# A change to a kernel

A Trainium2 kernel in raw Bass. Each change is traced through the code before it is run; then its result is given, and at the end why.

## The inputs

From the reference program:

~~~python
D_MODEL = 1024
BATCH = 1
SEQ = 512
DEPTH = 2
GRID_W = 64
CTX_LEN = 256
EPS = 1e-6
CONV_K = 3
DN_HEADS = 4
DN_DK = 128
DN_DV = 128
DN_DIRS = 2
DN_CHUNK = 64
ATT_HEADS = 8
ATT_KV_HEADS = 2
ATT_HD = 64
ATT_GROUPS = ATT_HEADS // ATT_KV_HEADS
Q_BLOCK = 128
ROPE_THETA = 10000.0
ROPE_AXIS_DIM = ATT_HD // 2
SC_DIM = D_MODEL
D_FF = 2816
N_EVEN = (DEPTH + 1) // 2
N_ODD = DEPTH // 2
DN_K_W = DN_HEADS * DN_DK
DN_V_W = DN_HEADS * DN_DV
DN_SCAL_W = DN_DIRS * DN_HEADS
ATT_Q_W = ATT_HEADS * ATT_HD
ATT_KV_W = ATT_KV_HEADS * ATT_HD
OFF_DN_K = 0
OFF_DN_V = OFF_DN_K + DN_K_W
OFF_DN_ALPHA = OFF_DN_V + DN_V_W
OFF_DN_BETA = OFF_DN_ALPHA + DN_SCAL_W
OFF_ATT_K = OFF_DN_BETA + DN_SCAL_W
OFF_ATT_V = OFF_ATT_K + ATT_KV_W
KV_COLS = OFF_ATT_V + ATT_KV_W
QO_DN_Q = 0
QO_DN_G = QO_DN_Q + DN_K_W
QO_ATT_Q = QO_DN_G + DN_V_W
Q_COLS = QO_ATT_Q + ATT_Q_W
PROJ_COLS = KV_COLS + Q_COLS
MIX_W = DN_V_W + ATT_Q_W
kernel_name = 'hybrid_deltanet_gqa_shortconv_dit_trunk'
~~~

The reference program's inputs, by name, type and shape:

~~~text
x: float32 [1, 512, 1024]
c: float32 [1, 1024]
ctx: float32 [1, 256, 1024]
c_ctx: float32 [1024]
mod_w: float32 [2, 1024, 6144]
mod_b: float32 [2, 6144]
norm_mix_pre: float32 [2, 1024]
norm_mix_post: float32 [2, 1024]
norm_ffn_pre: float32 [2, 1024]
norm_ffn_post: float32 [2, 1024]
hyb_w_in: float32 [1, 1024, 2832]
hyb_w_out: float32 [1, 1024, 1024]
dn_conv_w: float32 [1, 3, 1536]
dn_a_log: float32 [1, 2, 4]
dn_dt_bias: float32 [1, 2, 4]
dn_out_norm: float32 [1, 128]
att_q_norm: float32 [1, 64]
att_k_norm: float32 [1, 64]
sc_w_in: float32 [1, 1024, 3072]
sc_conv_w: float32 [1, 3, 1024]
sc_w_out: float32 [1, 1024, 1024]
ffn_w_up: float32 [2, 1024, 5632]
ffn_conv_w: float32 [2, 3, 2816]
ffn_w_down: float32 [2, 2816, 1024]
~~~

## The kernel

This version passes the check below. Parts that the changes do not touch are left out, as marked.

~~~python
import numpy as np
from contextlib import ExitStack
import concourse.bass as bass
from concourse import mybir
F32 = mybir.dt.float32
F32R = mybir.dt.float32r
ALU = mybir.AluOpType
ACT = mybir.ActivationFunctionType
AX = mybir.AxisListType
P = 128
D_MODEL, SEQ, CTX = 1024, 512, 256
ALL = CTX + SEQ
# ... lines 13 to 16 left out
HEADS, DK = 4, 128
DIRS = 2
A_HEADS, A_KV, HD = 8, 2, 64
GRID_W, ROPE_THETA = 64, 10000.0
NT = ALL // P
NTC = CTX // P
NL = NT - NTC
# ... lines 24 to 41 left out
def hybrid_trunk(nc, A, out):
    ctx = ExitStack()
    with ctx:
# ... lines 45 to 53 left out
        def view(tile, pat, **k):
            return tile[:, :].rearrange(pat, **k)
# ... lines 56 to 73 left out
        def region(name, cols, at, dt=F32):
            return place(name, cols, dt, R + int(at * K))
# ... lines 76 to 91 left out
        mraw_a = [place(f"mod_raw_a{i}", 16 * P, F32, a0) for i, a0 in
                  enumerate([ring_at + KC * UW * 4 * j for j in range(2, 6)] + [R + j * K for j in (32, 40, 96, 104)])]
# ... lines 94 to 96 left out
        mraw_e = [view(place(f"mod_raw_e{i}", KC * UW, F32, a0), "p (k n) -> p k n", n=UW)
                  for i, a0 in enumerate((tmp_at, R + 73 * K))]
# ... lines 99 to 106 left out
        kT = view(region("kT", HEADS * ALL, 0), "p (h t) -> p h t", t=ALL)
        qT = view(region("qT", HEADS * SEQ, 12), "p (h t) -> p h t", t=SEQ)
        vT = view(region("vT", HEADS * ALL, 20), "p (h t) -> p h t", t=ALL)
        gT = view(region("gT", HEADS * SEQ, 32), "p (h t) -> p h t", t=SEQ)
        aq = view(region("aq", HEADS * SEQ, 40), "p (h t) -> p h t", t=SEQ)
        ak = region("ak", ALL, 48)
        av = region("av", ALL, 51)
        ab = region("ab", ALL, 54)
        nsm = region("item_dev", 96, 57)
        sqt = [region(f"sqt{i}", ALL, 63 + 3 * i) for i in range(2)]
# ... lines 117 to 120 left out
        S = [view(region(f"S{d}", HEADS * P, 65 + 2 * d), "p (h t) -> p h t", t=P) for d in range(2)]
# ... lines 122 to 129 left out
        kd = [heads(region(f"dn_kd{d}", HEADS * P, a0)) for d, a0 in enumerate((55, 62))]
        XT = [[heads(region(f"dn_xt{d}{i}", HEADS * P, a0)) for i, a0 in enumerate(at)] for d, at in enumerate(((71, 73), (81,)))]
        X = [[heads(region(f"dn_x{d}{i}", HEADS * P, a0)) for i, a0 in enumerate(at)] for d, at in enumerate(((75,), (77, 79)))]
# ... lines 133 to 148 left out
        aq_lo = view(region("aq_lo", HEADS * SEQ, 96, F32R), "p (h t) -> p h t", t=SEQ)
        ak_hi = region("ak_hi", ALL, 104, F32R)
# ... lines 151 to 164 stand in the diff
        def bank(b, n=512, o=0):
            return PS[:, b * 512 + o:b * 512 + o + n]
        sems = {}
        def sem(name):
            if name not in sems:
                sems[name] = ctx.enter_context(nc.semaphore(name))
            return sems[name]
# ... lines 172 to 187 left out
        NPAIR, NITEM = HEADS, HEADS * NT
        VALUE_LAG = 2
        MIX_DONE = (3, 4, 5, 6, 1, 2, 7, 8)
        COLUMN_LAG = 4
        HALF = [slice(0, HD), slice(HD, 2 * HD)]
# ... lines 193 to 195 left out
        def mod_block(g, lag):
            i, odd = divmod(g - lag, 2)
# ... lines 198 to 203 stand in the diff
        def slot_of(j):
            if j < LATE:
# ... lines 206 to 241 left out
        C = lambda k, n=1: const[:, k:k + n, :].rearrange("p k n -> p (k n)")
        ident, ones = C(C_ID), C(C_ONE)
# ... lines 244 to 247 left out
        R1C, R2C, SXX, SU, SV = (dev[:, 2 * NL + NL * i:3 * NL + NL * i] for i in range(5))
# ... lines 249 to 261 left out
        def norm_sums(j, q):
            return bank(sum_bank(j, q), NL, NL * q)
        def bc(a, n):
            return a.unsqueeze(2).to_broadcast([a.shape[0], a.shape[1], n])
# ... lines 266 to 275 left out
        def conv_jobs(u):
            if u < 4 or u in (6, 7):
                kind, first = (kT, 0) if u < 2 else (vT, 4) if u < 4 else (qT, 8)
                for stream in ("ctx", "lat") if u < 4 else ("lat",):
                    for r in range(2):
                        hd = 2 * (u % 2) + r
                        cols = slice(0, SEQ) if u > 4 else slice(0, CTX) if stream == "ctx" else slice(CTX, ALL)
                        yield stream, r, kind[:, hd, cols], hyb_bank(u, stream, r), first + hd
        items = ([(kT[:, h, :], ALL) for h in range(HEADS)] + [(qT[:, h, :], SEQ) for h in range(HEADS)]
                 + [(aq[:, h, :], SEQ) for h in range(HEADS)] + [(ak[:, :], ALL)])
# ... lines 286 to 290 left out
        def item_col(e, j):
            return e * NT + j if e < 4 else 4 * NT + (e - 4) * NL + j if e < 8 else 4 * (NT + NL) + 2 * (NL * (e - 8) + j)
        item_cols = [slice(0, 4 * NT), slice(4 * NT, 4 * (NT + NL)), slice(4 * (NT + NL), 4 * (NT + NL) + 8 * NL + 2 * NT)]
        def att_part(l):
            if l < 4:
                return aq[:, l, :], item_col(8 + l, 0), vec[:, 0, V_QN:V_QN + 1]
            cols, j = ((slice(CTX, ALL), NTC), (slice(0, CTX), 0))[l - 4]
            return ak[:, cols], item_col(12, j), vec[:, 0, V_KN:V_KN + 1]
        def rope_tile(l):
            e = ROPE_ORDER[l]
            return aq[:, e, :] if e < 4 else ak[:, CTX:ALL]
# ... lines 302 to 307 left out
        def _(sp):
# ... lines 309 to 317 left out
            def mod_source(j):
                layer, part = divmod(8 + j, MODS // 2)
# ... lines 320 to 326 left out
            def load_mod_pair(j):
# ... lines 328 to 333 left out
                    sp.wait_ge(sem("Z"), 4 * NT)
                elif s == 5:
# ... lines 336 to 342 stand in the diff
            def raw_free(u):
                sp.wait_ge(sem("w_lo"), cnt(u - 1))
# ... lines 345 to 352 left out
            sp.dma_start(alog[:, 0:8], A["dn_a_log"][0].rearrange("d h -> (d h)").unsqueeze(0).to_broadcast([P, 8])).then_inc(sem("gate_in"), 16)
            sp.dma_start(alog[:, 8:16], A["dn_dt_bias"][0].rearrange("d h -> (d h)").unsqueeze(0).to_broadcast([P, 8])).then_inc(sem("gate_in"), 16)
            for u in range(2, 12):
# ... lines 356 to 369 left out
                else:
                    for r in range(2):
                        for a in range(2):
                            o, to = O_AQ + a * 4 * HD + (2 * (u - 10) + r) * HD, r * P + a * HD
                            sp.dma_start(rv[s][:, :, to:to + HD], w_in[:, :, o:o + HD]).then_inc(sem(f"w_raw{s}"), 16)
                for j in early_at(u - 2):
                    load_early(j)
            def load_wout(u):
# ... lines 378 to 381 left out
                for a in range(2):
                    part = w_out[512 + 256 * a:768 + 256 * a, cols]
                    sp.dma_start(rv[s][HD * a:HD * (a + 1), 4:8, :], part.rearrange("(t p) n -> p t n", p=HD)).then_inc(sem(f"w_raw{s}"), 16)
# ... lines 385 to 442 left out
            sp.wait_ge(sem("stored"), 16 * NL)
        @block.tensor
        def _(pe):
            mm, tr = nc.tensor.matmul, nc.tensor.transpose
# ... lines 447 to 464 left out
            def mod_column(b, m, acc):
                mm(bank(b, 1, m), acc, ones[:, 0:1], start=True, stop=True).then_inc(sem("mod_done"), 1)
# ... lines 467 to 499 left out
            tr(bank(6, 2 * KC, P), vrow[cr, 0, :], const[cr, C_ID, cr]).then_inc(sem("cT"), 1)
# ... lines 501 to 597 left out
            def att_rows(l):
# ... lines 599 to 601 left out
                for j in range(t.shape[1] // P):
                    for half in range(2):
                        c = c0 + 2 * j + half
                        i = mm(bank(6, P, j * P)[HD * half:HD * (half + 1)], nsm[:, c:c + 1].to_broadcast([P, HD]),
                               ident, start=True, stop=True)
# ... lines 607 to 690 left out
                    pe.wait_ge(sem("S"), k - 1)
# ... lines 692 to 743 left out
                pe.wait_ge(sem("S"), k - 1)
                gate_rows(k, 4 + k % 2).then_inc(sem("gc"), 1)
            def row_fill(p, j, f):
# ... lines 747 to 749 left out
                else:
                    pe.wait_ge(sem("mx"), maxima(n))
# ... lines 752 to 758 stand in the diff
                        m = mm(bank(2 + half, 384), q[r, p, qs], k[r, ks], start=i == 0, stop=i == 2)
                m.then_inc(sem("sc"), 1)
            def value_turns():
                pe.wait_ge(sem("XF"), 2 * NT)
                for n in range(NT):
                    i = tr(bank(n // 4, P, P * (n % 4)), av[:, n * P:(n + 1) * P], ident)
                i.then_inc(sem("V"), 1)
            def scores_turned(g):
# ... lines 767 to 773 stand in the diff
                    pe.wait_ge(sem("pexp"), g - 1)
                if n == 0:
                    pe.wait_ge(sem("dg"), p + 1)
                ks = slice(n * P, (n + 1) * P)
                for i, (k, q) in enumerate(((ak_hi, aq_hi), (ak_hi, aq_lo), (ak_lo, aq_hi))):
                    for half, r in enumerate(HALF):
                        mm(bank(b + half), k[r, ks], q[r, p, :], start=i == 0, stop=False)
# ... lines 781 to 811 stand in the diff
                mod_column(column_bank(j), column_at(j) + part, slot_tile(j)[:, 0, part * P:(part + 1) * P])
            def head_sums(h):
                pe.wait_ge(sem("osq"), 2 * h + 1)
                for j in range(NL):
                    i = mm(bank(2, 1, 448 + NL * h + j), osq[:, j * P:(j + 1) * P], ones[:, 0:1], start=True, stop=True)
                i.then_inc(sem("osq"), 1)
# ... lines 818 to 824 stand in the diff
                    i = tr(bank(3, P, j * P), odev[:, NL * h + j:NL * h + j + 1].to_broadcast([P, P]), ident)
                i.then_inc(sem("osd"), 1)
# ... lines 827 to 879 left out
            def warm(b, n):
                for i in range(n):
                    mm(bank(b), ident, const[:, C_ID:C_ID + 4, :].rearrange("p k n -> p (k n)"), start=True, stop=True)
            for j in range(2, NL):
                for f in range(2):
                    row_fill(0, j, f)
            for g in range(NITEM + VALUE_LAG):
                p, n = divmod(g, NT)
                fills = p + 1 < NPAIR and n < 4
                if g < NITEM:
# ... lines 890 to 896 left out
                    head_sums(g - 12)
                for j in columns:
# ... lines 899 to 906 stand in the diff
                    mod_part(j, 1)
# ... lines 908 to 918 stand in the diff
            slot = [0]
            def first_pair(b0, U, h_count, b_warm, lag=3):
# ... lines 921 to 940 left out
            def sum_of(src, j, q, first=False, last=False):
                for n in range(NL):
                    i = mm(bank(sum_bank(j, q), 1, NL * q + n), src[:, n * P:(n + 1) * P], ones[:, 0:1],
                           start=first and n == 0, stop=last and n == NL - 1)
# ... lines 945 to 976 left out
            def out_units(u0, j, when):
                b0 = out_base(j)
                for u in range(4):
# ... lines 980 to 982 left out
                    if u == 0:
                        if j:
                            pe.wait_ge(sem("scb"), KC - 2)
# ... lines 986 to 995 stand in the diff
                                hi, lo = tcol(r)(wh, k), tcol(r)(wl, k)
                                mm(bank(b0 + r), hi, mix_hi[:, k, :], start=k == 0, stop=False)
# ... lines 998 to 1002 left out
                    for r in range(2):
# ... lines 1004 to 1008 left out
                            mod_columns(range(SC0 + 3 * t - 6, min(SC0 + 3 * t, PAIRS)))
                        bank_free(j, t)
# ... lines 1011 to 1017 stand in the diff
                            i = last_tile(j, bank(b0 + t % 4), tcol(r), KC, mix_hi, mix_lo, s)
                        i.then_inc(sem("tile"), 1)
            def turn_tile(src, n_done):
# ... lines 1021 to 1023 left out
                for n in range(NL):
                    i = tr(bank(spare(3), P, n * P), src[:, n * P:(n + 1) * P], ident)
                i.then_inc(sem("tg"), 1)
            def turn_last(c):
                pe.wait_ge(sem("yev"), 3 * KC + c + 1)
                for n in range(NL):
                    i = tr(bank(spare(3) + 1 + n // 2, P, 2 * P * (n % 2) + P * (c - TURNED)), y[:, c, n * P:(n + 1) * P], ident)
# ... lines 1031 to 1127 left out
        def _(act):
            def split_hi(u, s):
                act.wait_ge(sem(f"w_raw{s}"), rawcount(u, s))
                act.wait_ge(sem("tile"), cnt(2 * u - 2))
                nc.scalar.activation(whi[s][:, :], raw[s][:, :], ACT.Copy).then_inc(sem("w_hi"), 1)
# ... lines 1133 to 1147 left out
            def mod_copy(n):
                act.wait_ge(sem("mod_a"), KC)
                nc.scalar.activation(mod_row[0:2, n * SEQ:(n + 1) * SEQ], bank(n)[0:2], ACT.Copy).then_inc(sem("mrow"), 1)
# ... lines 1151 to 1160 left out
            for half in range(2):
                act.dma_start(vrow[V_QN:V_QN + 1, 0, half * HD:(half + 1) * HD], A["att_q_norm"]).then_inc(sem("vec_in"), 16)
                act.dma_start(vrow[V_KN:V_KN + 1, 0, half * HD:(half + 1) * HD], A["att_k_norm"]).then_inc(sem("vec_in"), 16)
# ... lines 1164 to 1188 left out
            def group_sd(g):
                act.wait_ge(sem("nst"), ITEM_GROUPS[g][-1] + 1)
                nc.scalar.activation(nsm[:, item_cols[g]], bank(ITEM_BANK[g])[:, item_cols[g]], ACT.Sqrt,
                                     scale=1.0 / HD if g == 2 else 1.0, bias=eps[:, :]).then_inc(sem("nsd"), 1)
            dnw = lambda k, j: vec[:, 2, 12 * k + j:12 * k + j + 1]
            for u in range(U_WOUT):
# ... lines 1195 to 1198 left out
                for stream, r, dst, ps, j in jobs:
# ... lines 1200 to 1203 left out
                    nc.scalar.activation(dst, ps, ACT.Copy, scale=dnw(1, j)).then_inc(sem("cv1"), 1)
# ... lines 1205 to 1254 left out
            def gather(k):
# ... lines 1256 to 1258 left out
                for q in range(P // B32):
                    b = slice(B32 * q, B32 * (q + 1))
                    i = nc.scalar.activation(g[b, m0:m0 + HEADS, :], L[k][b, :, b], ACT.Copy)
                i.then_inc(sem("gat"), 1)
            def operand_hi(i):
                src, hi, _ = split_part(i)
                act.wait_ge(sem("rope"), i + 1)
                nc.scalar.activation(hi, src, ACT.Copy).then_inc(sem("qkh"), 1)
# ... lines 1267 to 1273 left out
            for s in range(NT):
                k = 2 * s
                act.wait_ge(sem("rp"), k + 2)
                nc.scalar.activation(flat(rvb[1]), bank(5), ACT.Copy).then_inc(sem("rv1"), 1)
                act.wait_ge(sem("vnp"), k + 1)
                nc.scalar.activation(flat(vnb[0]), bank(4), ACT.Copy).then_inc(sem("vn0"), 1)
# ... lines 1280 to 1287 left out
                if s == 4:
                    act.wait_ge(sem("ex"), 4 * NT)
                    act.wait_ge(sem("inv"), 6)
                    for i in range(3):
                        operand_hi(i)
                if s == 5:
                    for i in range(3, 5):
# ... lines 1295 to 1308 stand in the diff
                slot = mraw_c[slot_of(j)]
                if half == 0:
                    act.wait_ge(sem(f"mod_in{slot_of(j)}"), landed(j))
                for k in range(4 * half, 4 * half + 4):
# ... lines 1313 to 1328 stand in the diff
                if g == 16:
                    act.wait_ge(sem("osq"), 2 * HEADS)
                    act.wait_ge(sem("mx"), maxima(8 * NPAIR))
                    nc.scalar.activation(odev[:, :], bank(2, HEADS * NL, 448), ACT.Sqrt, scale=1.0 / DK,
# ... lines 1333 to 1341 stand in the diff
                    nc.scalar.activation(osq[:, :], oT[:, g - 11, :], ACT.Square).then_inc(sem("osq"), 1)
                if 19 <= g < 23:
                    act.wait_ge(sem("on"), 2 * (g - 19) + 2)
                    nc.scalar.activation(mix_hi[:, g - 19, :], oT[:, g - 19, :], ACT.Copy).then_inc(sem("on_hi"), 1)
# ... lines 1346 to 1352 stand in the diff
            act.wait_ge(sem("norm_w"), 2)
            def y_squares(j, t):
# ... lines 1355 to 1384 left out
            def ffn(f, U_UP, U_DOWN):
                cw = lambda k, j: vec[:, 3 + f, bass.ds(j + 22 * k, 1)]
                def up_pair(i, par, j0):
# ... lines 1388 to 1391 left out
                    for r in range(2):
                        act.wait_ge(sem("mid"), cnt(tl(r) - 3))
                        nc.scalar.activation(tmp[2 * par + r][:, :], bank(up_base(f, par) + r), ACT.Copy, scale=cw(1, 2 * i + (2 * j0 + r))).then_inc(sem("c1"), 1)
# ... lines 1395 to 1401 left out
                    for r in range(2):
                        act.wait_ge(sem("g_free"), tl(r) + 1)
                        nc.scalar.activation(mid_hi[:, bass.ds(2 * i + (2 * j0 + r), 1), :].rearrange("p c t -> p (c t)"), tmp[2 * par + r][:, :], ACT.Copy).then_inc(sem("ghi"), 1)
# ... lines 1405 to 1426 left out
            def turned(g, dst):
                act.wait_ge(sem("tg"), g + 1)
                nc.scalar.activation(dst, bank(spare(3)).rearrange("p (n t) -> p n t", t=P), ACT.Copy).then_inc(sem("te"), 1)
# ... lines 1430 to 1434 left out
            def cx(i, par, j0):
                tl = lambda r: 2 * i + (2 * j0 + r)
                for part in range(2):
                    act.wait_ge(sem("tile"), 4 * i + (2 * (U_SCIN + 2 * j0 + part) + 2))
                    split_hi(2 * i + (U_SCIN + 2 * j0 + part + 2), part)
                    for r in range(2):
                        if part == 0:
                            act.wait_ge(sem("scv"), cnt(tl(r) - 3))
                            nc.scalar.activation(tmp[2 * par + r][:, :], bank(up_base(1, par) + r), ACT.Copy).then_inc(sem("scc"), 1)
                        else:
                            act.wait_ge(sem("scu"), tl(r) + 1)
                            nc.scalar.activation(cv[:, bass.ds(tl(r), 1), :].rearrange("p c t -> p (c t)"), tmp[2 * par + r][:, :], ACT.Copy, scale=scw(1, tl(r))).then_inc(sem("scv1"), 1)
# ... lines 1447 to 1451 left out
            def gate_b(i):
                for s in range(2):
                    act.wait_ge(sem("tile"), 4 * i + (2 * (U_SCIN + 8 + s) + 2))
                    split_hi(2 * i + (U_SCIN + 8 + s + 2), s)
                    for r in range(2):
                        t = 4 * i + (2 * s + r)
                        act.wait_ge(sem("scb"), t + 1)
                        nc.scalar.activation(mix_hi[:, bass.ds(t, 1), :].rearrange("p c t -> p (c t)"), tmp[2 * s + r][:, :], ACT.Copy).then_inc(sem("mhi"), 1)
# ... lines 1460 to 1466 left out
        def _(dve):
# ... lines 1468 to 1471 left out
            def rstd(idx, n):
                dve.wait_ge(sem("sd"), idx + 1)
                cols = slice(NL * idx, NL * idx + n // P)
                V.reciprocal(dev[:, cols], dev[:, cols]).then_inc(sem("rstd"), 1)
            def apply_pre(hb, X, t4, row, n, pre, shift, hi, lo):
                def low(c):
                    dve.wait_ge(sem("h_hi"), KC * hb + c + 1)
                    V.scalar_tensor_tensor(out=lo[:, c, :], in0=t4[c % 2][:, 0:n], scalar=shift(c),
                                               in1=f32(hi[:, c, :]), op0=ALU.add, op1=ALU.subtract).then_inc(sem("h"), 1)
# ... lines 1481 to 1509 left out
            V.tensor_tensor(modv[:, 0, 0:16, :], bank(0, 32).rearrange("p (m w) -> p m w", w=2),
                            bc(vec[:, 1, 0:16], 2), ALU.add).then_inc(sem("modv"), 1)
# ... lines 1512 to 1522 left out
            def recip(g):
                dve.wait_ge(sem("nsd"), g + 1)
                V.reciprocal(nsm[:, item_cols[g]], nsm[:, item_cols[g]]).then_inc(sem("nrc"), 1)
# ... lines 1526 to 1532 left out
            for u in range(U_WOUT):
# ... lines 1534 to 1536 left out
                for stream in ("ctx", "lat"):
                    mine = [j for j in jobs if j[0] == stream]
                    for _, r, dst, ps, j in mine:
                        dve.wait_ge(sem("cv1"), cnt(n1 + 2 - r if stream == "ctx" else n1 + 1))
                        n = dst.shape[1]
                        V.scalar_tensor_tensor(out=dst[:, 1:n], in0=ps[:, 0:n - 1], scalar=dnw(0, j), in1=dst[:, 1:n],
                                                   op0=ALU.mult, op1=ALU.add).then_inc(sem("cv2"), 1)
                        n1 += 1
                    for _, r, dst, ps, j in mine:
                        dve.wait_ge(sem("cv2"), n2 + 1)
                        n = dst.shape[1]
                        V.scalar_tensor_tensor(out=dst[:, 0:n - 1], in0=ps[:, 1:n], scalar=dnw(2, j),
                                                   in1=dst[:, 0:n - 1], op0=ALU.mult, op1=ALU.add).then_inc(sem("ev"), 1)
                        n2 += 1
                if not jobs:
                    for e in EVENTS:
# ... lines 1553 to 1556 left out
                        ps = hyb_bank(*e)
# ... lines 1558 to 1563 left out
                        elif u == 5:
                            dst, ps = ab[0:16, cols], ps[0:16]
# ... lines 1566 to 1569 left out
                        V.tensor_copy(dst, ps).then_inc(sem("ev"), 1)
                early_products(u)
                if u == 8:
# ... lines 1573 to 1576 left out
                    V.tensor_tensor(smallv[:, 7], abt[:, :, 0:8], bh(alog[:, 8:16], NT), ALU.add).then_inc(sem("z"), 1)
# ... lines 1578 to 1581 left out
                if u == 9:
                    dve.wait_ge(sem("gate_v"), 1)
                    dve.wait_ge(sem("gate_a"), 4)
                    V.tensor_tensor(smallv[:, 5], smallv[:, 5], smallv[:, 6], ALU.add).then_inc(sem("gate_v"), 1)
# ... lines 1586 to 1590 left out
            sums = bank(5, 192).rearrange("p (j n c) -> p j n c", j=3, c=8)[:, :, 0:NT]
# ... lines 1592 to 1596 left out
            V.tensor_tensor(smallv[:, 4], sums[:, 2], smallv[:, 2], ALU.subtract).then_inc(sem("gcv"), 1)
            V.tensor_copy(smallv[:, 5], sums[:, 2]).then_inc(sem("gcv"), 1)
# ... lines 1599 to 1608 left out
            def vec_part(l, m, n, b, at):
                V.tensor_tensor(modv[:, l, m:m + n, 0], bank(b, n, at), vec[:, 1, MODS * l + m:MODS * l + m + n],
                                ALU.add).then_inc(sem("modv"), 1)
# ... lines 1612 to 1624 left out
            def rope(l):
# ... lines 1626 to 1631 left out
                if 1 <= l <= 5:
                    dve.wait_ge(sem("shuf"), 2 * l)
                    dve.wait_ge(sem("rcos"), l)
                    V.tensor_tensor(rope_tile(l - 1), rope_tile(l - 1), tmp[(l - 1) % 4][:, :], ALU.add).then_inc(sem("rope"), 1)
# ... lines 1636 to 1642 left out
            def gathered(g):
                dve.wait_ge(sem("gat"), 2 * GROUP * (g + 1))
                dve.wait_ge(sem("unit"), 2)
                V.transpose(fin[g][:, :], gat[g][:, :]).then_inc(sem("inv"), 1)
            def eliminate(g, j):
# ... lines 1648 to 1650 left out
                if j == 0:
                    dve.wait_ge(sem("inv"), 3 * g + 1)
# ... lines 1653 to 1655 left out
                V.tensor_tensor(p, x[:, 0:j + 1, j:j + 1].to_broadcast(shape),
                                f[:, j, j + 1:B32].unsqueeze(1).to_broadcast(shape), ALU.mult).then_inc(sem("elim"), 1)
                dve.wait_ge(sem("elim"), 2 * ((B32 - 1) * g + j) + 1)
                V.tensor_tensor(x[:, 0:j + 1, j + 1:B32], x[:, 0:j + 1, j + 1:B32], p, ALU.subtract).then_inc(sem("elim"), 1)
            def inverted(g):
                dve.wait_ge(sem("elim"), 2 * (B32 - 1) * (g + 1))
                V.transpose(fin[g][:, :], tinv[:, :].rearrange("p (c i) -> p i c", i=B32)).then_inc(sem("inv"), 1)
                V.transpose(gat[g][:, :], tinv[:, :]).then_inc(sem("inv"), 1)
            def masked(k, level):
                d = k % 2
                dve.wait_ge(sem("Z"), z_count(k // 2, level, d))
                if level == 0:
# ... lines 1668 to 1670 left out
                    V.tensor_tensor(all_high32(zs[d]), bank(2 * d + 1, 2 * P).rearrange("p (h r x) -> p h r x", h=HEADS, r=2),
                                    mask.unsqueeze(1).to_broadcast([P, HEADS, 2, B32]), ALU.mult).then_inc(sem("zs"), 1)
# ... lines 1673 to 1675 left out
            def joined(k):
                d = k % 2
                dve.wait_ge(sem("dT"), 2 * k + 1)
                V.tensor_tensor(all_high32(XT_of(k)), all_high32(XT_of(k)), bank(2 * d + 1, 2 * P).rearrange("p (h r x) -> p h r x", h=HEADS, r=2), ALU.add).then_inc(sem("Xa"), 1)
                dve.wait_ge(sem("dT"), 2 * k + 2)
                V.tensor_tensor(all_low32(X_of(k)), all_low32(X_of(k)), bank(2 * d, 2 * P).rearrange("p (h r x) -> p h r x", h=HEADS, r=2), ALU.add).then_inc(sem("Xa"), 1)
# ... lines 1682 to 1716 left out
                    dve.wait_ge(sem("S"), k - 1)
# ... lines 1718 to 1721 left out
                i.then_inc(sem("S"), 1)
# ... lines 1723 to 1834 left out
            def late_adds(j):
                t, n = slot_tile(j), late_sums(j) - 3
                dve.wait_ge(sem("mod_prod"), j - EARLY // 2 + 1)
                V.tensor_tensor(t[:, 0:4, :], t[:, 0:4, :], t[:, 4:8, :], ALU.add).then_inc(sem("late"), 1)
                dve.wait_ge(sem("late"), n + 1)
                V.tensor_tensor(t[:, 0:2, :], t[:, 0:2, :], t[:, 2:4, :], ALU.add).then_inc(sem("late"), 1)
# ... lines 1841 to 1843 left out
                V.tensor_tensor(sums_tile(j), t[:, 0, :], t[:, 1, :], ALU.add).then_inc(sem("late"), 1)
            for j in range(2, NL):
# ... lines 1846 to 1862 stand in the diff
            def gated(h):
                dve.wait_ge(sem("osd"), h + 3)
                V.scalar_tensor_tensor(out=oT[:, h, :], in0=oT[:, h, :], scalar=vec[:, 0, V_DNOUT:V_DNOUT + 1],
                                       in1=bank(3), op0=ALU.mult, op1=ALU.mult).then_inc(sem("on"), 1)
                dve.wait_ge(sem("on"), 2 * h + 1)
                V.tensor_tensor(oT[:, h, :], oT[:, h, :], gT[:, h, :], ALU.mult).then_inc(sem("on"), 1)
# ... lines 1869 to 1872 left out
            for g in range(NITEM):
                p, n = divmod(g, NT)
# ... lines 1875 to 1881 stand in the diff
                    if n == 3:
                        row_peak(p + 1)
                if p and n == 4:
                    inverse_sums(p - 1)
                if g == 17:
                    dve.wait_ge(sem("osd"), 1)
                    V.reciprocal(odev[:, :], odev[:, :]).then_inc(sem("osd"), 1)
                if p and n == 5:
                    heads_normed(p - 1)
                if 18 <= g < 22:
# ... lines 1892 to 1897 stand in the diff
            inverse_sums(3)
            heads_normed(3)
# ... lines 1900 to 1902 left out
            def y_tile(j, t):
# ... lines 1904 to 1909 left out
                if j < 3 and 1 <= t < ACC:
                    dve.wait_ge(sem("xz"), xz_count(j, t))
                    V.tensor_tensor(tmp[3][:, :], tmp[3][:, :], qx[t % 2][:, :], ALU.add).then_inc(sem("xz"), 1)
# ... lines 1913 to 1921 left out
            def boundary(j, u, pre, hb, shift):
                dve.wait_ge(sem("sd"), 2 * j + 3)
                V.reciprocal(R1C, R1C).then_inc(sem("rstd"), 1)
# ... lines 1925 to 1928 left out
                V.scalar_tensor_tensor(out=SV, in0=norm_sums(j, 2), scalar=2.0, in1=SU, op0=ALU.mult, op1=ALU.add).then_inc(sem("bs"), 1)
# ... lines 1930 to 1934 left out
                V.tensor_tensor(SXX, SXX, SU, ALU.add).then_inc(sem("bs"), 1)
# ... lines 1936 to 1938 left out
                V.reciprocal(R2C, R2C).then_inc(sem("rstd"), 1)
# ... lines 1940 to 1944 left out
                def low(c):
                    dve.wait_ge(sem("h_hi"), KC * hb + c + 1)
                    V.scalar_tensor_tensor(out=h_lo[:, c, :], in0=tmp[c % 2][:, :], scalar=shift(c),
                                           in1=f32(h_hi[:, c, :]), op0=ALU.add, op1=ALU.subtract).then_inc(sem("h"), 1)
                scaled(0)
                for c in range(KC):
# ... lines 1951 to 1953 left out
                    V.tensor_tensor(x[:, c, :], x[:, c, :], y[:, c, :], ALU.add).then_inc(sem("x_new"), 1)
# ... lines 1955 to 1963 left out
            def last_boundary():
                dve.wait_ge(sem("sd"), 9)
                V.reciprocal(R1C, R1C).then_inc(sem("rstd"), 1)
# ... lines 1967 to 1970 left out
                for n in range(NL):
                    V.scalar_tensor_tensor(out=xT[:, n, w:], in0=bank(spare(3) + 1 + n // 2, 2 * P, 2 * P * (n % 2)),
                                           scalar=R1C[:, n:n + 1], in1=xT[:, n, w:], op0=ALU.mult, op1=ALU.add)
                    V.scalar_tensor_tensor(out=xT[:, n, 0:w], in0=zT[:, n, 0:w], scalar=R1C[:, n:n + 1],
                                           in1=xT[:, n, 0:w], op0=ALU.mult, op1=ALU.add).then_inc(sem("out_ev"), 1)
            def conv(src, acc, w, name, count, last):
                for r in range(2):
                    V.scalar_tensor_tensor(out=acc(r)[:, 1:SEQ], in0=src(r)[:, 0:SEQ - 1], scalar=w(0, r),
                                               in1=acc(r)[:, 1:SEQ], op0=ALU.mult, op1=ALU.add).then_inc(sem(name), 1)
                for r in range(2):
                    dve.wait_ge(sem(name), count(r))
                    V.scalar_tensor_tensor(out=acc(r)[:, 0:SEQ - 1], in0=src(r)[:, 1:SEQ], scalar=w(2, r),
                                               in1=acc(r)[:, 0:SEQ - 1], op0=ALU.mult, op1=ALU.add).then_inc(sem(last), 1)
# ... lines 1984 to 2066 left out
        def _(pool):
            G = nc.gpsimd
# ... lines 2069 to 2078 left out
            def mod_add(n, dst, a, b):
                if n % 3:
                    pool.wait_ge(sem("mod_acc"), n)
                G.tensor_tensor(dst, a, b, ALU.add).then_inc(sem("mod_acc"), 1)
# ... lines 2083 to 2097 left out
            def unit_blocks():
                G.memset(tinv[:, :], 0.0).then_inc(sem("unit"), 1)
            def unit_diagonal(g):
                pool.wait_ge(sem("unit"), 2 * g + 5)
                G.memset(tinv[:, 0:B32 * B32:B32 + 1], 1.0).then_inc(sem("unit"), 1)
            def scaled(k):
                d, n = k % 2, CHUNK_ORDER[k % 2][k // 2]
                pool.wait_ge(sem("M"), k + 1)
                G.tensor_tensor(L[k][:, :, :], L[k][:, :, :], bc(smallv[:, 1, n, 4 * d:4 * d + 4], P), ALU.mult).then_inc(sem("Lb"), 1)
            def expand(dst, src, k):
# ... lines 2108 to 2111 left out
                G.tensor_tensor(dst[:, :, :].rearrange("p h (q j) -> p h q j", j=B32), a, mask, ALU.mult).then_inc(sem("ex"), 1)
            def expand_turned(k):
                g = k // (2 * GROUP)
                pool.wait_ge(sem("inv"), 3 * g + 2)
# ... lines 2116 to 2121 left out
            def expand_plain(k):
                g = k // (2 * GROUP)
                pool.wait_ge(sem("inv"), 3 * g + 3)
# ... lines 2125 to 2129 left out
            def operand_lo(i):
                src, hi, lo = split_part(i)
                pool.wait_ge(sem("qkh"), i + 1)
                G.tensor_tensor(lo, src, f32(hi), ALU.subtract).then_inc(sem("qk"), 1)
            pool.wait_ge(sem("dn_ready"), 1)
            for g in range(2):
                G.memset(gat[g][:, :].rearrange("p (j m) -> p j m", m=B32)[:, :, 2 * GROUP * HEADS:], 0.0).then_inc(sem("unit"), 1)
            for d in range(2):
                G.memset(zs[d][:, :, :], 0.0).then_inc(sem("unit"), 1)
# ... lines 2139 to 2148 left out
            for s in range(-1, NT):
                k = 2 * s
                for e in (k, k + 1):
                    if e >= 4:
                        pool.wait_ge(sem("QB"), e - 3)
                        G.tensor_tensor(tb[e % 2][:, :, :], tb[e % 2][:, :, :], bh(C(C_TRI + e % 2), HEADS), ALU.mult).then_inc(sem("intra"), 1)
                if s + 2 < NT:
                    expand_turned(k + 4)
                if 0 <= s < 5:
                    pool.wait_ge(sem("shuf"), 2 * s + 1)
                    G.tensor_tensor(rope_tile(s), rope_tile(s), cosT[:, :], ALU.mult).then_inc(sem("rcos"), 1)
                if 0 <= s < NT - 1:
                    for e in (k + 2, k + 3):
# ... lines 2162 to 2164 left out
                        G.tensor_tensor(kg[e % 2][:, :, :], kT[:, :, tok], qg[e % 2][:, :, :], ALU.mult).then_inc(sem("kg"), 1)
# ... lines 2166 to 2169 left out
                if 1 <= s < NT - 1:
                    for e in (k + 2, k + 3):
                        n = CHUNK_ORDER[e % 2][s + 1] - NTC
                        G.tensor_tensor(qg[e % 2][:, :, :], qg[e % 2][:, :, :], qT[:, :, n * P:(n + 1) * P], ALU.mult).then_inc(sem("qg"), 1)
                if s == 4:
# ... lines 2175 to 2178 left out
                    pool.wait_ge(sem("inv"), 6)
                    G.memset(f32(one_r)[:, :], 1.0).then_inc(sem("vset"), 1)
            for i in range(2, 5):
                operand_lo(i)
# ... lines 2183 to 2191 stand in the diff
                    pool.wait_ge(sem("st"), NT * (p - 1))
                m = peak[:, 8 * (p % 2):8 * (p % 2) + 8]
                G.tensor_tensor(diag[p % 2][:, :].rearrange("p (j t) -> p j t", t=HD), bh(fold[:, :], 8), bc(m, HD),
# ... lines 2195 to 2201 stand in the diff
                    peak_diag(g // NT + 1)
                for j in mod_block(g, 1):
                    mod_parts(j)
            for j in range(4):
                for t in range(1, ACC):
# ... lines 2207 to 2210 left out
                    G.tensor_tensor(a[:, :], a[:, :], q[t % 2][:, :], ALU.add).then_inc(sem("ya"), 1)
                    if j < 3:
                        pool.wait_ge(sem("zsq"), KC * j + t + 1)
                        G.tensor_tensor(acc_z[:, :], acc_z[:, :], qz[t % 2][:, :], ALU.add).then_inc(sem("ya"), 1)
def constants():
# ... lines 2216 to 2225 left out
    c[:, C_BLK] = r // HD == q // HD
    t = np.arange(SEQ)
    inv = (np.float32(ROPE_THETA) ** (-np.arange(0, HD // 2, 2, dtype=np.float32) / np.float32(HD // 2))).astype(np.float32)
    ang = np.concatenate([(t // GRID_W).astype(np.float32)[:, None] * inv, (t % GRID_W).astype(np.float32)[:, None] * inv], 1)
    pair = (i % HD) // 2
# ... lines 2231 to 2248 left out
~~~

## The check

Each version is built for the chip and then run in the instruction-level simulator with its race detector on. The run must end, and the outputs must be finite and agree with the reference within bounds. A version can fail by a data race, a semaphore race, a deadlock, NaN or inf, wrong values, a read of memory that it has not written, or a refusal by the build. The simulator fills memory that was never written with NaN and refuses most reads of bytes that still belong to an earlier tile.

## Change 1, to the kernel above

~~~diff
--- before.py
+++ after.py
@@ -151,14 +151,13 @@
         ak_lo = region("ak_lo", ALL, 58, F32R)
         top = region("att_top", 2 * 16, 107)
         peak = region("att_peak", 2 * 8, 107.125)
-        isum = region("att_isum", 8, 107.1875)
         one_r = region("one_r", P, 107.5, F32R)
         prob = [region(f"prob{i}", 2 * SEQ, 62 + 4 * i) for i in range(4)]
         diag = [region(f"peak_diag{i}", SEQ, 40 + 2 * i, F32R) for i in range(2)]
         fold = region("neg_fold", HD, 44)
-        V1 = [view(region(f"V1{i}", NT * P, 116 + 3 * i), "p (n t) -> p n t", t=P) for i in range(2)]
-        att_o = region("att_o", SEQ, 48)
-        att_s = region("att_s", SEQ, 50)
+        Vt = view(region("Vt", NT * P, 116), "p (n t) -> p n t", t=P)
+        psum = [region(f"prob_sum{i}", 2 * SEQ, 78 + 4 * i) for i in range(2)]
+        att_r = region("att_r", SEQ, 50)
         att_n = region("att_n", SEQ, 52)
         osq = region("o_square", SEQ, 86)
         PS = ctx.enter_context(nc.psum_tensor("ps", [P, 8 * 512], F32))
@@ -198,6 +197,8 @@
             return [ATT0 + i] if odd and 0 <= i < LATE - ATT0 else []
         def maxima(fills):
             return 2 * fills + (fills - 1) // 8
+        def sums_added(g):
+            return (NT - 1) * (g // NT) + g % NT
         def fills_before(g):
             p, n = divmod(g, NT)
             return 8 * min(p + 1, NPAIR) + (2 * min(n, 4) if p + 1 < NPAIR else 0)
@@ -336,7 +337,8 @@
                     sp.wait_ge(sem("o"), 8)
                     sp.wait_ge(sem("S"), 2 * NT - 2)
                 if j == LATE:
-                    sp.wait_ge(sem("pv"), 2 * NITEM)
+                    sp.wait_ge(sem("pv"), NITEM)
+                    sp.wait_ge(sem("hn"), 3 * NPAIR - 2)
                 if j == SC0:
                     sp.wait_ge(sem("tile"), 2 * U_SCIN)
                 sp.dma_start(slot_tile(j)[:, :, :], mod_source(j)).then_inc(sem(f"mod_in{s}"), 16)
@@ -752,7 +754,7 @@
                 if f == 0:
                     pe.wait_ge(sem("qk"), p + 2)
                 if p == 3 and j == f == 0:
-                    pe.wait_ge(sem("hn"), 4)
+                    pe.wait_ge(sem("hn"), 2)
                 qs, ks = slice(j * P, (j + 1) * P), slice(384 * f, 384 * (f + 1))
                 for i, (q, k) in enumerate(((aq_hi, ak_hi), (aq_lo, ak_hi), (aq_hi, ak_lo))):
                     for half, r in enumerate(HALF):
@@ -767,7 +769,7 @@
                 p, n = divmod(g, NT)
                 b = 4 * (g % 2)
                 if g == 0:
-                    pe.wait_ge(sem("V"), 3)
+                    pe.wait_ge(sem("V"), 2)
                     pe.wait_ge(sem("oe"), 8)
                     pe.wait_ge(sem("vset"), 1)
                 if g >= 2:
@@ -781,31 +783,24 @@
                 for half, r in enumerate(HALF):
                     m = mm(bank(b + half), one_r[r, :], diag[p % 2][r, :], start=False, stop=True)
                 m.then_inc(sem("st"), 1)
-            def values(g, half):
+            def values(g):
                 p, n = divmod(g, NT)
                 pe.wait_ge(sem("pexp"), g + 1)
-                if g == 0:
-                    pe.wait_ge(sem("vset"), 3)
-                if n == 0 and p:
-                    pe.wait_ge(sem("ov"), 4 * (p - 1) + 2 * half + 2)
-                mm(bank(6 + half), V1[half][:, n, :], prob[g % 4][:, half * SEQ:(half + 1) * SEQ], start=n == 0,
-                   stop=n == NT - 1).then_inc(sem("pv"), 1)
-            def sums_turned(p):
-                pe.wait_ge(sem("ov"), 4 * (p + 1))
+                if n == 0 and p >= 2:
+                    pe.wait_ge(sem("hn"), 3 * (p - 1))
+                for half, r in enumerate(HALF):
+                    i = mm(bank(6 + p % 2)[r], Vt[:, n, r], prob[g % 4][:, half * SEQ:(half + 1) * SEQ],
+                           start=n == 0, stop=n == NT - 1)
+                i.then_inc(sem("pv"), 1)
+            def sums_spread(p):
+                pe.wait_ge(sem("ps"), (NT - 1) * (p + 1))
                 pe.wait_ge(sem("mx"), maxima(8 * min(p + 3, NPAIR)))
+                if p:
+                    pe.wait_ge(sem("hn"), 3 * p - 1)
                 if p == 2:
                     pe.wait_ge(sem("on"), 7)
-                if p == 3:
-                    pe.wait_ge(sem("hn"), 12)
-                for j in range(NL):
-                    i = tr(bank(3, P, j * P), att_s[:, j * P:(j + 1) * P], ident)
-                i.then_inc(sem("hn"), 1)
-            def inverse_rows(p):
-                pe.wait_ge(sem("hn"), 4 * p + 2)
-                for j in range(NL):
-                    for half, r in enumerate(HALF):
-                        c = 2 * j + half
-                        i = mm(bank(3, P, j * P)[r], isum[:, c:c + 1].to_broadcast([P, HD]), ident, start=True, stop=True)
+                for half, r in enumerate(HALF):
+                    i = mm(bank(3)[r], ones[:, r], psum[p % 2][:, half * SEQ:(half + 1) * SEQ], start=True, stop=True)
                 i.then_inc(sem("hn"), 1)
             def mod_part(j, part):
                 pe.wait_ge(sem("mod_acc"), acc_c(j))
@@ -818,7 +813,7 @@
             def head_rows(h):
                 if h == 0:
                     pe.wait_ge(sem("osd"), 2)
-                    pe.wait_ge(sem("hn"), 8)
+                    pe.wait_ge(sem("hn"), 5)
                 else:
                     pe.wait_ge(sem("on"), 2 * h - 1)
                 for j in range(NL):
@@ -899,8 +894,6 @@
                     mod_part(j, 0)
                 if fills:
                     row_fill(p + 1, n, 0)
-                if g >= VALUE_LAG:
-                    values(g - VALUE_LAG, 0)
                 if fills:
                     pe.wait_ge(sem("mx"), maxima(fills_before(g) + 1))
                 for j in columns:
@@ -908,11 +901,9 @@
                 if fills:
                     row_fill(p + 1, n, 1)
                 if g >= VALUE_LAG:
-                    values(g - VALUE_LAG, 1)
+                    values(g - VALUE_LAG)
                 if p in (1, 2, 3) and n == 4:
-                    sums_turned(p - 1)
-                if p in (1, 2, 3) and n == 5:
-                    inverse_rows(p - 1)
+                    sums_spread(p - 1)
                 if 18 <= g < 22:
                     head_rows(g - 18)
             tcol = lambda r: (lambda w, k: w[slot[0]][:, k, r * P:(r + 1) * P])
@@ -986,10 +977,8 @@
                         else:
                             pe.wait_ge(sem("pexp"), NITEM)
                         for k in range(KC):
-                            if j == 0 and k == 3:
-                                sums_turned(3)
-                            if j == 0 and k == 5:
-                                inverse_rows(3)
+                            if j == 0 and k == 1:
+                                sums_spread(3)
                             ready, count = when(k)
                             pe.wait_ge(sem(ready), count)
                             for r in range(2):
@@ -1011,7 +1000,7 @@
                         if j == 0 and t == 2:
                             pe.wait_ge(sem("modv"), 4)
                         if j == 0 and t == 3:
-                            pe.wait_ge(sem("hn"), 4 * NPAIR)
+                            pe.wait_ge(sem("hn"), 3 * NPAIR)
                         if t < KC - 1:
                             i = mm3(bank(b0 + t % 4), tcol(r), KC, mix_hi, mix_lo, s)
                         else:
@@ -1295,14 +1284,13 @@
                         operand_hi(i)
             act.wait_ge(sem("V"), 1)
             act.wait_ge(sem("rp"), 2 * NT)
-            for half, r in enumerate(HALF):
-                nc.scalar.activation(V1[half][:, :, r], bank(0, ALL).rearrange("p (n t) -> p n t", t=P)[:, :, r],
-                                     ACT.Copy).then_inc(sem("V"), 1)
+            nc.scalar.activation(Vt[:, :, :].rearrange("p n t -> p (n t)"), bank(0, ALL), ACT.Copy).then_inc(sem("V"), 1)
             act.wait_ge(sem("oe"), 8)
             def exponentials(g):
                 act.wait_ge(sem("st"), g + 1)
                 if g >= 4:
-                    act.wait_ge(sem("pv"), 2 * (g - 3))
+                    act.wait_ge(sem("pv"), g - 3)
+                    act.wait_ge(sem("ps"), sums_added(g - 4) if (g - 4) % NT else sums_added(g - 3))
                 nc.scalar.activation(prob[g % 4][:, :], bank(4 * (g % 2), 2 * SEQ), ACT.Exp,
                                      scale=HD ** -0.5).then_inc(sem("pexp"), 1)
             def mod_products(j, half):
@@ -1313,16 +1301,8 @@
                     i = nc.scalar.activation(slot[:, k, :], slot[:, k, :], ACT.Copy, scale=cvec[:, k, 0:1])
                 if half:
                     i.then_inc(sem("mod_prod"), 1)
-            def heads_out(p):
-                if p:
-                    act.wait_ge(sem("hn"), 4 * p)
-                for half, r in enumerate(HALF):
-                    act.wait_ge(sem("pv"), 2 * (NT * p + NT - 1) + half + 1)
-                    nc.scalar.activation(att_o[r, :], bank(6 + half)[r], ACT.Copy).then_inc(sem("ov"), 1)
-                    q = HALF[1 - half]
-                    nc.scalar.activation(att_s[q, :], bank(6 + half)[q], ACT.Copy).then_inc(sem("ov"), 1)
             def head_hi(p):
-                act.wait_ge(sem("hn"), 4 * (p + 1))
+                act.wait_ge(sem("hn"), 3 * (p + 1))
                 nc.scalar.activation(mix_hi[:, HEADS + p, :], att_n[:, :], ACT.Copy).then_inc(sem("ahh"), 1)
             for g in range(NITEM):
                 exponentials(g)
@@ -1333,9 +1313,7 @@
                                          bias=eps[:, :]).then_inc(sem("osd"), 1)
                 for j, half in mod_half(g):
                     mod_products(j, half)
-                if g in (7, 13, 19):
-                    heads_out(g // NT - 1)
-                if g in (12, 18):
+                if g in (13, 19):
                     head_hi(g // NT - 2)
                 if 11 <= g < 15:
                     act.wait_ge(sem("osq"), 2 * (g - 11))
@@ -1346,7 +1324,6 @@
             act.wait_ge(sem("mix0"), HEADS + 2)
             split_hi(U_WOUT, 0)
             head_hi(2)
-            heads_out(3)
             act.wait_ge(sem("mod_done"), 2 * LATE)
             split_hi(U_WOUT + 1, 1)
             head_hi(3)
@@ -1846,17 +1823,28 @@
                 for f in range(2):
                     row_max(0, j, f)
             row_peak(0)
+            def probability_sums(g):
+                p, n = divmod(g, NT)
+                if n == 0:
+                    return
+                dve.wait_ge(sem("pexp"), g + 1)
+                if n == 1:
+                    if p >= 2:
+                        dve.wait_ge(sem("hn"), 3 * (p - 2) + 1)
+                    a = prob[(g - 1) % 4]
+                else:
+                    dve.wait_ge(sem("ps"), sums_added(g) - 1)
+                    a = psum[p % 2]
+                V.tensor_tensor(psum[p % 2][:, :], a[:, :], prob[g % 4][:, :], ALU.add).then_inc(sem("ps"), 1)
             def inverse_sums(p):
-                dve.wait_ge(sem("hn"), 4 * p + 1)
-                sums = bank(3).rearrange("p (j h t) -> p j h t", h=2, t=HD)
-                inv = isum[:, :].rearrange("p (j h) -> p j h", h=2)
-                V.reciprocal(inv[:, :, 0], sums[:, :, 1, 0])
-                V.reciprocal(inv[:, :, 1], sums[:, :, 0, 0]).then_inc(sem("hn"), 1)
+                dve.wait_ge(sem("hn"), 3 * p + 1)
+                V.reciprocal(att_r[:, :], bank(3)).then_inc(sem("hn"), 1)
             def heads_normed(p):
-                dve.wait_ge(sem("hn"), 4 * p + 3)
+                dve.wait_ge(sem("hn"), 3 * p + 2)
+                dve.wait_ge(sem("pv"), NT * (p + 1))
                 if p:
                     dve.wait_ge(sem("ahh"), p)
-                V.tensor_tensor(att_n[:, :], att_o[:, :], bank(3), ALU.mult).then_inc(sem("hn"), 1)
+                V.tensor_tensor(att_n[:, :], att_r[:, :], bank(6 + p % 2), ALU.mult).then_inc(sem("hn"), 1)
             def heads_lo(p):
                 dve.wait_ge(sem("ahh"), p + 1)
                 V.tensor_tensor(mix_lo[:, HEADS + p, :], att_n[:, :], f32(mix_hi[:, HEADS + p, :]), ALU.subtract).then_inc(sem("mix0"), 1)
@@ -1875,7 +1863,9 @@
                 fills = p + 1 < NPAIR and n < 4
                 if fills:
                     row_max(p + 1, n, 0)
-                if g in (12, 18):
+                if g:
+                    probability_sums(g - 1)
+                if g in (14, 20):
                     heads_lo(p - 2)
                 if fills:
                     row_max(p + 1, n, 1)
@@ -1892,6 +1882,7 @@
                     gated(g - 18)
                 if 20 <= g:
                     gated_lo(g - 20)
+            probability_sums(NITEM - 1)
             dve.wait_ge(sem("mod_done"), 2 * (ATT0 + 8))
             split_lo(U_WOUT, 0)
             heads_lo(2)
@@ -2183,9 +2174,6 @@
             pool.wait_ge(sem("rp"), 2 * NT)
             pool.wait_ge(sem("kd"), 2 * NT)
             pool.wait_ge(sem("Sp"), 2 * NT - 2)
-            for half in range(2):
-                r = HALF[1 - half]
-                G.memset(V1[half][:, :, r], 1.0).then_inc(sem("vset"), 1)
             def peak_diag(p):
                 pool.wait_ge(sem("mx"), 17 * (p + 1))
                 if p >= 2:
@@ -2195,7 +2183,7 @@
                                 ALU.mult).then_inc(sem("dg"), 1)
             pool.wait_ge(sem("qk"), 5)
             G.tensor_tensor(fold[:, :], const[:, C_NEG, 0:HD], const[:, C_NEG, HD:P], ALU.add).then_inc(sem("vset"), 1)
-            pool.wait_ge(sem("vset"), 4)
+            pool.wait_ge(sem("vset"), 2)
             peak_diag(0)
             for g in range(NITEM):
                 if g % NT == 4 and g < NITEM - 2:
~~~

### Trace

1. The diff, hunk by hunk.
 - Regions: `isum`, `V1`, `att_o`, `att_s` go; `Vt` (116), `psum[0..1]` (78, 82) and `att_r` (50) come.
 - `sums_added(g)` is new.
 - SP's `LATE` load waits `pv` NITEM and `hn` 10.
 - `row_fill` waits `hn` 2; `scores_turned` waits `V` 2.
 - `values(g)` fills one bank, 6 + p%2, by halves of the partitions; `pv` rises once per g.
 - `sums_spread(p)` replaces two PE steps on bank 3.
 - `head_rows` waits `hn` 5; the loop and `out_units` calls move; tile t == 3 waits `hn` 12.
 - ACT: one `Vt` copy, `exponentials` waits `ps`, `heads_out` goes, `head_hi` moves.
 - DVE: `probability_sums`, and new `inverse_sums` and `heads_normed`.
 - Pool: ones memsets go; `vset` wait becomes 2.

2. Space. A `psum` tile has 1024 floats, 4 KiB: 78–82 and 82–86. `prob` ends at 62+16 = 78 and `osq` starts at 86, so neither overlaps. `Vt` is 768 floats, 3 KiB, inside the old V1 span. `att_r` is 50–52, the old `att_s` bytes, and `att_n` starts at 52.

3. Who held 78–86 before? Printed, among others: `dn_x` at 77 and 79, `dn_xt` at 81, each of these 2 KiB. The first `psum` write follows `pexp` 2, hence `st`, hence PE's `oe` 8 wait, which lies after the inverses' use. Whether a `mraw_c` slot lies there is in left-out lines; only `if s == 5` with its `o` and `S` waits shows. This stays an unseen line.

4. `att_r` over `ak` (48–51) and `av` (51–54): first written at DVE g=10. `value_turns` came before PE's scores, and Pool's `peak_diag(0)` follows `qk` 5, so `dg` 1, which PE needed at g=0, means all operand splits read `ak`. Closed by `pool.wait_ge(sem("qk"), 5)`.

5. `V` and `vset`. `V`: PE gives 1, the single ACT copy gives 2; PE waits 2. `vset`: `one_r` gives 1, `fold` gives 2; Pool waits 2, PE 1 for `one_r`. Counts agree. `Vt` is written whole, so no unwritten read remains where the memsets were.

6. Is the arithmetic right? `Vt[:, n, r]` is the kv head's 64 columns, so bank[r] gets V·prob for that half. `ones[:, r]` is [128, 64], so `bank(3)[r]` holds the column sum of `psum` over all tokens in 64 equal rows. `att_r` is its reciprocal, times bank 6 or 7 lane by lane. Values match the old quotient.

7. Accumulation bits in `values`. The two halves write partitions 0–63 and 64–127, so different quadrants of one bank. The Trainium skill (PSUM) states that a first matmul clears bits in the bank on the quadrants written only, so half 1's start leaves half 0's group alone. `sums_spread` starts and stops in each half.

8. `psum` chain. Pair 0: g=1 adds prob[0]+prob[1], `ps` 1; g=2 waits `ps` sums_added(2)−1 = 1; g=5 gives 5. Pair 1, g=7: sums_added 6, writing psum[1]. Pair 2, g=13: waits `hn` 1, spread(0) done with psum[0]. Last, g=23: `ps` 20. `sums_spread(p)` waits 5, 10, 15, 20.

9. `prob` reuse. `exponentials(4)` overwrites slot 0: n=0, so `sums_added(1)` = 1, the sum that reads slots 0 and 1. `exponentials(10)`: g−4=6, n=0, waits sums_added(7)=6. `exponentials(23)`: g−4=19, waits 16. `pv` g−3 covers PE's read. Both readers are covered.

10. Does that wait lock? ACT at g=10 needs the sum of 7, made at DVE iteration 8, which needs `pexp` 8 and fills that PE issues before. DVE iteration g needs only earlier exponentials. It advances.

11. `hn`, three per pair: spread, reciprocal, product. Could spread(p) arrive before product(p−1) and release `head_hi(p-1)` at 3p? `sums_spread(p)` itself waits `hn` only for 3p−1 (reciprocal). But it also waits `ps` 5(p+1), whose last increment is DVE's `probability_sums(6p+5)` at iteration 6p+6, while `heads_normed(p-1)` is at 6p+5. The skill calls VectorE's queue strict FIFO and says the next op normally starts after the pipe empties, and the increments come from those two ops in turn. For p=1: product(0) at 11, sum at 12; p=3: product(2) at 23, then the trailing `probability_sums(NITEM - 1)`. So 3, 6 and 9 are met by products. For 9 this rests on DVE order rather than on a named `hn` wait; for 3 and 6 PE has also waited `hn` 3 in `values(12)` and `hn` 6 in `values(18)` before the spread.

12. Bank 3. spread(0) at PE g=10 waits `mx` for 24 fills; reciprocal(0) reads it; `row_fill(3,0,0)` at g=12 waits `hn` 2, which is that reciprocal. spread(1) at g=16 waits all 32 fills and `hn` 2. `head_rows(0)` waits `hn` 5, reciprocal(1). spread(2) waits `on` 7, gated(3)'s read, and spread(3) waits `hn` 8. Tile 3 waits 12. Every reader is followed by a wait.

13. Banks 6 and 7. Pair 0 in 6, 1 in 7, 2 in 6, 3 in 7. `values(12)` waits `hn` 3, product(0); `values(18)` waits 6, product(1), at DVE g=17. Product(0) waits `pv` 6, while PE writes bank 7. Different banks, no collision. Pair 3's read of 7 ends at `hn` 12; tile 3 waits it before later banks. What bank `sum_bank` gives is left out.

14. `att_n`. product(1) at g=17 waits `ahh` 1 and follows heads_lo(0) at g=14; ACT's head_hi(0) is at g=13, needing `hn` 3 from DVE g=11. heads_lo(1) at g=20 needs ahh 2 from ACT g=19. product(3) follows heads_lo(2). `att_r` to product: wait 3p+2 covers the DVE read-after-write.

15. `MIX_DONE` expects heads_lo(0), heads_lo(1), then gated_lo(0..3). New order: g=14, g=20, and gated_lo(0) later in the body of g=20. Kept: k=4 and 5 at counts 1 and 2.

16. Tail. spread(3) at k=1 needs `ps` 20 and `hn` 8, neither depending on `out_units`. ACT's head_hi(2) needs 9, then ahh 3 frees heads_lo(2); reciprocal(3), product(3), head_hi(3), k=7. No cycle in printed lines.

17. SP's new `hn` 10 now needs PE's first out unit, so W_out's first raw tile must be issued before the `LATE` load in SP's queue. That order is in left-out lines. Value 10 can only mean spread(3), which also follows every DVE read of `prob`.

18. Operands: `V.reciprocal` reads one PSUM input, the product has one PSUM and one SBUF input, both write fp32 SBUF. The Trainium skill (PSUM) bars only a second PSUM tensor input. Legal.

19. Weighing: no printed line fails. The riskiest access is `head_hi` reading `att_n` on a shared `hn`, closed by `pe.wait_ge(sem("ps"), (NT - 1) * (p + 1))`. Residual doubts are slots at 78–86 and SP's order. The forecast is a pass.

Verdict before the run: it passes the check (chance of passing: 75 in 100).

### Result

The version passed the check. It also gave the right result on a Trainium2 chip.

## Why change 1 passed

A near version failed with a data race:

~~~text
RaceCondition: Single-core race (core 0)
WRITE(mod_raw_f0_110) without proper synchronization with prior op READ(prob2_190) which is DVE instruction #569, but this WRITE is only synchronized with DVE instructions through #564. The current op is SDMA packets on HWDGE queue of SP (qSPDynamicHW) engines 0,1,2,3,4,5,6,7,8,9,10,11,12,13,14,15 (#65 on engine 0).
Prior Instruction I-10057 : DVE TensorTensor wait:S[ps]>=18 out=[dt.float32@prob_sum1_197_set:[[1024, 128], [1, 1024]]] in=[dt.float32@prob_sum1_197_set:[[1024, 128], [1, 1024]], dt.float32@prob2_190_set:[[1024, 128], [1, 1024]]] op=AluOpType.add  update:S[ps]++1
[cut]
~~~

From that version to this one:

~~~diff
--- before.py
+++ after.py
@@ -339,4 +339,5 @@
                 if j == LATE:
                     sp.wait_ge(sem("pv"), NITEM)
+                    sp.wait_ge(sem("hn"), 3 * NPAIR - 2)
                 if j == SC0:
                     sp.wait_ge(sem("tile"), 2 * U_SCIN)
~~~

The change gives `prob` a second reader. Besides PE's `values`, DVE's `probability_sums` now reads each slot. The `LATE` load then writes over those bytes, and its wait `sp.wait_ge(sem("pv"), NITEM)` is raised by PE's reads only.

Through `pexp`, `pv` 24 also covers `exponentials(23)`, which waits `ps` for `sums_added(19)` = 16. PE also issues `sums_spread(2)`, with its wait for `on` 7, before `values(23)`; on DVE that `on` comes from `gated(3)` at g=21, after the sum for g=20 that raises `ps` to 17. The sums that raise `ps` to 18 through 20 stay unordered with the load.

The near version lacked one line and shows this. Its message names a DVE TensorTensor waiting `ps` >= 18 and reading `prob2`: the sum for g=22, since `sums_added(22)` = 19 and 22 % 4 = 2. SP's write of `mod_raw_f0` raced it.

`sp.wait_ge(sem("hn"), 3 * NPAIR - 2)` closes this. Its value is 10. The tenth increment is `sums_spread(3)`, which first waits `ps` for (NT - 1) * 4 = 20, so every sum has finished. Product(2) at g=23 precedes the trailing `probability_sums(NITEM - 1)` on DVE, so `hn` stands at 9 before the spread.

The rule comes from the code and the message: a load into reused memory must follow every reader.

The trace in hindsight. The forecast was right. Step 17 decided it: "Value 10 can only mean spread(3), which also follows every DVE read of `prob`", though step 19 ranked the shared `hn` of `head_hi` as riskier.



Steps 3, 13 and 17 rested partly on left-out lines: the earlier holders of 78–86, `sum_bank`, and SP's issue order. The pass settles these for the simulator. The reported right result on a chip agrees with it for that run.

To carry over. When a change adds a reader on another engine to a buffer whose bytes a later DMA reuses, check that the DMA's waits reach that reader's last access, tracing each semaphore back to the instruction that raises it.
